# A change to a kernel

A Trainium2 kernel in Tile for eight cores. Each change is traced through the code before it is run; then its result is given, and at the end why.

## The inputs

From the reference program:

~~~python
D_MODEL = 2048
BATCH = 1
SEQ = 512
DEPTH = 1
CHUNK = 64
Q_BLOCK = 128
SB_HEAD_DIM = 64
SB_WIDTH = D_MODEL // 2
SB_HEADS = SB_WIDTH // SB_HEAD_DIM
CONV_GROUP_DIM = 64
CONV_WIDTH = D_MODEL // 4
CONV_GROUPS = CONV_WIDTH // CONV_GROUP_DIM
CONV_KERNEL = 31
SG_HEAD_DIM = 128
SG_WIDTH = D_MODEL // 4
SG_HEADS = SG_WIDTH // SG_HEAD_DIM
SG_CHUNK = 128
D_MIX = SB_WIDTH + CONV_WIDTH + SG_WIDTH
D_IN_PROJ = 3 * SB_WIDTH + 2 * CONV_WIDTH + 2 * SG_WIDTH
D_FF = ((8 * D_MODEL // 3 + 255) // 256) * 256
FFN_CONV_KERNEL = 3
EPS = 1e-6
kernel_name = 'hybrid_sb_conformer_sgmlp_block'
_first_inputs = setup_float32
_narrow_inputs = setup_float32
~~~

The reference program's inputs, by name, type and shape, before any split over the cores:

~~~text
x: bfloat16 [1, 512, 2048]
mix_norm: bfloat16 [1, 2048]
w_in: bfloat16 [1, 2048, 5120]
conv_w: bfloat16 [1, 31, 512]
conv_b: bfloat16 [1, 512]
conv_ln_g: bfloat16 [1, 512]
conv_ln_b: bfloat16 [1, 512]
sg_v_norm: bfloat16 [1, 512]
sg_w: bfloat16 [1, 4, 128, 128]
sg_b: bfloat16 [1, 4, 128]
merge_norm: bfloat16 [1, 2048]
w_out: bfloat16 [1, 2048, 2048]
ffn_norm: bfloat16 [1, 2048]
w_gate: bfloat16 [1, 2048, 5632]
w_up: bfloat16 [1, 2048, 5632]
ffn_conv_w: bfloat16 [1, 3, 5632]
ffn_conv_b: bfloat16 [1, 5632]
w_down: bfloat16 [1, 5632, 2048]
final_norm: bfloat16 [2048]
~~~

## The kernel

This version passes the check below. Parts that the changes do not touch are left out, as marked.

~~~python
from concourse import mybir
import concourse.bass as bass
from contextlib import ExitStack
BF = mybir.dt.bfloat16
F32 = mybir.dt.float32
F32R = mybir.dt.float32r
ACT = mybir.ActivationFunctionType
ALU = mybir.AluOpType
AX = mybir.AxisListType
ET = mybir.EngineType
EPS = 1e-6
KT = 16
CH = 256
PAD = 16
def input_shard_spec():
    a = ("core_a", "core_b", "hbm")
    return {
        "x": (None, a, None),
        "w_gate": (None, None, a),
        "w_up": (None, None, a),
        "w_down": (None, a, None),
        "w_out": (None, None, a),
# ... lines 23 to 30 left out
class Merge:
    LAT = 0.17
    def __init__(self, banks=8):
        self.free = {}
        self.events = {}
        self.chains = []
        self.banks = banks
    def add(self, prio, gen):
        self.chains.append([prio, len(self.chains), gen, 0.0, None, None, None])
# ... lines 40 to 57 left out
    def run(self):
        live = [c for c in self.chains if self._advance(c)]
        while live:
            cand = []
            for c in list(live):
# ... lines 63 to 72 left out
                if step[0] == "X":
                    ts = [max(c[3] + self.LAT, self.free.get(e, 0.0)) for e in "AD"]
                    k = 0 if ts[0] + step[1] <= ts[1] + step[2] else 1
                    cand.append((ts[k], c[0], c[1], c, "AD"[k], step[1 + k]))
                    continue
                if len(step) > 2 and step[2] > self.banks - (c[0] >= 10) * (step[2] > 0):
                    continue
                same = c[5] == "P" and step[0] == "P"
                t = max(c[3] if same else c[3] + self.LAT, self.free.get(step[0], 0.0))
                cand.append((t, c[0], c[1], c, step[0], step[1]))
            if not live:
                break
            assert cand, [(c[0], c[4]) for c in live]
            best = min(cand, key=lambda e: e[:3])
            limit = best[0] + best[5] * (1.0 if best[1] >= 10 and best[4] != "P" else 0.6)
            best = min((e for e in cand if e[4] == best[4] and e[0] <= limit), key=lambda e: (e[1], e[0], e[2]))
            t, c, eng, dur = best[0], best[3], best[4], best[5]
            step = c[4]
# ... lines 91 to 93 left out
            if step[0] == "X":
                c[6] = eng
            elif len(step) > 2:
                self.banks -= step[2]
            if not self._advance(c):
                live.remove(c)
def kernel(tc, ins, outs):
    nc = tc.nc
    out = outs[0]
    V, S, T, G, SY = nc.vector, nc.scalar, nc.tensor, nc.gpsimd, nc.sync
    groups = [list(range(8))]
    S.preload_act_table_set("natural_log_exp_and_others")
    pid = nc.partition_id()
    head = pid // 2
    par = pid % 2
    with tc.sbuf_pool(name="cst", bufs=1) as cp, tc.sbuf_pool(name="wts", bufs=1) as wp, \
            tc.sbuf_pool(name="act", bufs=1) as ap, tc.sbuf_pool(name="tmp", bufs=2) as tp, \
            tc.psum_pool(name="ps", bufs=8) as pp, ExitStack() as late:
        stg = ExitStack()
        sa = stg.enter_context(tc.sbuf_pool(name="sa", bufs=1))
        late.enter_context(tc.manual_schedule(engines={ET.PE, ET.Activation, ET.DVE, ET.Pool, ET.SP}))
        def ps(name, dt=F32, n=512):
            return pp.tile([128, n], dt, name=name, tag="ps")
        x_in, w_in = ins["x"], ins["w_in"]
        xown = sa.tile([128, 1024], BF, name="xown")
        xt = sa.tile([64, 8, 256], BF, name="xt")
        stg0 = sa.tile([16, 128], BF, name="stg0")
        stg1 = sa.tile([36, 64], BF, name="stg1")
        stg2 = sa.tile([4, 128], BF, name="stg2")
        stg3 = sa.tile([24, 128], BF, name="stg3")
        gv = cp.tile([128, 128], BF, name="gv")
        sgb = cp.tile([128, 128], BF, name="sgb")
        sgw = sa.tile([128, 128], BF, name="sgw")
        fg8 = sa.tile([8, 256], BF, name="fg8")
        r_cw, r_cb, r_lg, r_lb, r_mc, NR = 1, 0, 32, 33, 34, 35
        r_fn, r_ms, r_mg = 0, 2, 3
        G.memset(stg3[:], 0.0)
        def ld(out_, in_):
            return SY.dma_start(out=out_, in_=in_)
        def new_w(name):
            return sa.tile([128, KT, 128], BF, name=name)
        def ld_w(w, o, c, n):
            return ld(w[:, :, o:o + n], w_in[0, :, bass.ds(c, n)].rearrange("(k p) c -> p k c", p=128))
        w_cv, w_q, w_k, w_u, w_v, w_vv = (new_w(f"w{i}") for i in range(6))
        fcw, fcb = ins["ffn_conv_w"], ins["ffn_conv_b"]
# ... lines 139 to 146 left out
        ld(stg1[r_mc:r_mc + 1, :], ins["merge_norm"][0:1, bass.ds(pid * 64 + 1024, 64)])
        ld(stg2[r_fn:r_fn + 2, :], ins["ffn_norm"][0].rearrange("(k p) -> k p", p=128))
        ld(sgw[:], ins["sg_w"][0, bass.ds(head, 1), :, :].rearrange("o i j -> (o i) j"))
        ld(stg2[r_ms:r_ms + 1, :], ins["merge_norm"][0:1, bass.ds(pid * 128, 128)])
        ld(stg2[r_mg:r_mg + 1, :], ins["merge_norm"][0:1, bass.ds(head * 128 + 1536, 128)])
        def ld_q(h):
            return ld(w_q[:, 8 * h:8 * h + 8, :], w_in[0, 1024 * h:1024 * h + 1024, bass.ds(pid * 128, 128)].rearrange("(k p) c -> p k c", p=128))
        ld_q(0)
        recent = []
        def bulk(out_, in_):
            d = SY.dma_start(out=out_, in_=in_)
            if len(recent) >= 2:
                tc.add_manual_dep(d.ins, recent[-2].ins.name,
                                  mybir.DependencyInfo(mybir.DependencyClass.Sync, mybir.DependencyReason.DATA),
                                  reason="bound the bulk loads in flight")
            recent.append(d)
            return d
        xo = ap.tile([64, 8, 256], BF, name="xo")
        wo_a = wp.tile([128, 8, 256], BF, name="wo_a")
        wo_b = wp.tile([128, 4, 256], BF, name="wo_b")
        wo_c = wp.tile([128, 4, 256], BF, name="wo_c")
        wo = ins["w_out"]
        wg = [wp.tile([128, KT, n], BF, name=f"wg{i}") for i, n in enumerate((384, 320))]
        wu = [wp.tile([128, KT, n], BF, name=f"wu{i}") for i, n in enumerate((384, 320))]
        def loads():
            yield ("ev", "gate")
            d = ld_q(1)
            tc.add_manual_dep(d.ins, hsent[-1].ins.name,
                              mybir.DependencyInfo(mybir.DependencyClass.Sync, mybir.DependencyReason.DATA),
                              reason="the exchange of h goes first")
            ld_w(w_k, 0, pid * 128 + 1024, 128)
            ld_w(w_u, 0, head * 128 + 4096, 128)
            ld(gv[:], ins["sg_v_norm"][0:1, bass.ds(head * 128, 128)].to_broadcast([128, 128]))
            ld(sgb[:], ins["sg_b"][0, bass.ds(head, 1), :].to_broadcast([128, 128]))
            ld_w(w_v, 0, head * 128 + 4608, 128)
            ld_w(w_vv, 0, pid * 128 + 2048, 128)
            ld(xt[:], x_in[0].rearrange("t (s c) -> t s c", s=8))
            yield ("set", "xo0")
            for k in range(3):
                ld(stg3[5 * k:5 * k + 5, :], fcw[0, k, 0:640].rearrange("(j p) -> j p", p=128))
            ld(stg3[15:18, 0:64], fcw[0, :, 640:704])
            ld(stg3[18:23, :], fcb[0, 0:640].rearrange("(j p) -> j p", p=128))
            ld(stg3[23:24, 0:64], fcb[0:1, 640:704])
            ld(fg8[:], ins["final_norm"].rearrange("(b c) -> b c", c=256))
            bulk(wo_b[:], wo[0, 1024:1536, :].rearrange("(p f) c -> p f c", f=4))
            bulk(wo_c[:], wo[0, 1536:2048, :].rearrange("(k p) c -> p k c", p=128))
            bulk(wo_a[:], wo[0, 0:1024, :].rearrange("(k p) c -> p k c", p=128))
            for i, (c0, n) in enumerate(((0, 384), (384, 320))):
                for w, nm in ((wg, "w_gate"), (wu, "w_up")):
                    for q in range(4):
                        bulk(w[i][:, 4 * q:4 * q + 4, :],
                             ins[nm][0, 512 * q:512 * q + 512, c0:c0 + n].rearrange("(k p) c -> p k c", p=128))
            yield ("set", "loads")
        ident = cp.tile([128, 128], BF, name="ident")
        G.memset(ident[:], 1.0)
        G.affine_select(out=ident[:], in_=ident[:], pattern=[[-1, 128]], compare_op=ALU.is_equal, fill=0.0, base=0, channel_multiplier=1)
        identf = cp.tile([128, 128], F32, name="identf")
        m2c = sa.tile([128, 128], F32, name="m2c")
# ... lines 205 to 207 left out
        epsc = cp.tile([128, 1], F32, name="epsc")
        G.memset(epsc[:], EPS)
        zeroc = cp.tile([128, 1], F32, name="zeroc")
        G.memset(zeroc[:], 0.0)
        m16 = cp.tile([128, 8, 16], F32, name="m16")
        sel = cp.tile([128, 8 * 144], BF, name="sel")
        gT = cp.tile([128, 16], F32, name="gT")
        cc_ = cp.tile([128, 28], F32, name="cc_")
        rsx = cp.tile([128, 2], F32, name="rsx")
        rs2b = [ap.tile([128, CH], F32, name=f"rs2b{c}") for c in range(2)]
        hs = [sa.tile([128, 512], BF, name=f"hs{c}") for c in range(2)]
        hsent = []
        dC0 = ap.tile([128, 8, 516], BF, name="dC0")
        cv_ = cp.tile([128, 36], F32, name="cv_")
        coef = cp.tile([128, 32], F32, name="coef")
        toep = sa.tile([128, 32, 64], BF, name="toep")
        bcen = cp.tile([128, 1], F32, name="bcen")
        sgwT = cp.tile([128, 128], BF, name="sgwT")
        fg = cp.tile([128, 256], F32, name="fg")
        fg2 = cp.tile([128, 256], F32, name="fg2")
        hTs = [ap.tile([128, 8, 512], BF, name=f"hT{c}") for c in range(2)]
        hT = [h[:].rearrange("p r (k t) -> p r k t", k=8) for h in hTs]
        qT = [ap.tile([128, CH], BF, name=f"qT{c}") for c in range(2)]
        kT = [ap.tile([128, CH], BF, name=f"kT{c}") for c in range(2)]
        vv = [ap.tile([128, 2, 128], BF, name=f"vv{c}") for c in range(2)]
        ht = ap.tile([128, PAD + 256], BF, name="ht")
        G.memset(ht[:, 0:PAD], 0.0)
        pS = [ap.tile([128, CH], BF, name=f"pS{c}") for c in range(2)]
        pG = [ap.tile([128, 128], BF, name=f"pG{c}") for c in range(2)]
        pB = [ap.tile([64, CH], BF, name=f"pB{c}") for c in range(2)]
        dS = [ap.tile([128, 8, CH], BF, name=f"dS{c}") for c in range(2)]
        dG = [ap.tile([128, 8, 128], BF, name=f"dG{c}") for c in range(2)]
        dB = [ap.tile([128, 4, CH], BF, name=f"dB{c}") for c in range(2)]
        halo = [ap.tile([128, 6, 2], F32, name=f"halo{c}") for c in range(3)]
        G.memset(halo[0][:], 0.0)
        cstack = [None]
        cc = None
        sems = []
        def open_cc(n, dests):
            nonlocal cc, sems
            if cstack[0] is not None:
                cstack[0].close()
            cstack[0] = ExitStack()
            cc = cstack[0].enter_context(tc.collective(replica_groups=groups, sems=n, shared_outs=dests))
            sems = list(cc.sems)
        def send(out_, src, **kw):
            s = sems.pop(0)
            inc = cc.remote_dma_broadcast_einops(out_, src, remote_sem=s, **kw)
            cc.wait_inc(s, inc, acquire=[out_])
        def rsqrt_(out_, in_, tmp, scale=1.0):
            S.activation(tmp, in_, ACT.Ln, bias=epsc[0:in_.shape[0]], scale=scale)
            S.activation(out_, tmp, ACT.Exp, scale=-0.5)
        def cpy(e, out_, in_, scale=None):
            if e == "A":
                S.activation(out_, in_, ACT.Copy, scale=1.0 if scale is None else scale)
            elif scale is None:
                V.tensor_copy(out_, in_)
            else:
                V.tensor_scalar(out_, in_, scale, None, ALU.mult)
        def mf(n):
            return n / 1950.0
        def mm(n):
            return n / 1950.0
        def col(r):
            return cc_[:, r:r + 1]
        open_cc(10, [d[:] for d in [xo] + hTs + dB + dG + dS + [dC0]])
        neg = cp.tile([128, 128], BF, name="neg")
        G.memset(neg[:], 0.0)
        G.affine_select(out=neg[:], in_=neg[:], pattern=[[1, 128]], compare_op=ALU.is_gt, fill=-1e38, base=0, channel_multiplier=-1)
        trif = sa.tile([128, 128], F32, name="trif")
        G.memset(trif[:], -1.0)
        G.affine_select(out=trif[:], in_=trif[:], pattern=[[-1, 128]], compare_op=ALU.is_ge, fill=0.0, base=0, channel_multiplier=1)
        tri = cp.tile([128, 128], F32R, name="tri")
        negonef = sa.tile([128, 128], F32, name="negonef")
        G.memset(negonef[:], -1.0)
        negone = cp.tile([128, 128], F32R, name="negone")
        ones = cp.tile([128, 128], BF, name="ones")
        G.memset(ones[:], 1.0)
        j128 = cp.tile([128, 128], BF, name="j128")
        G.memset(j128[:], 1.0 / 128)
        bm = cp.tile([128, 128], BF, name="bm")
# ... lines 289 to 291 left out
        cbm = sa.tile([128, 128], F32, name="cbm")
        cmat = sa.tile([128, 64], F32, name="cmat")
        m8 = cp.tile([128, 128], F32, name="m8")
# ... lines 295 to 297 left out
        sel8 = cp.tile([8, 128], BF, name="sel8")
        G.memset(sel8[:], 1.0)
        G.affine_select(out=sel8[:], in_=sel8[:], pattern=[[0, 16], [1, 8]], compare_op=ALU.is_equal, fill=0.0, base=0, channel_multiplier=-1)
        sel16 = cp.tile([8, 128], BF, name="sel16")
        G.memset(sel16[:], 1.0)
        G.affine_select(out=sel16[:], in_=sel16[:], pattern=[[1, 8], [0, 16]], compare_op=ALU.is_equal, fill=0.0, base=0, channel_multiplier=-1)
        def prep():
            yield ("at", 3.9)
            yield ("P", 0.1, 1)
            w = ps("warm", F32, 512)
# ... lines 308 to 318 left out
            V.tensor_copy(identf[:], ident[:])
            V.tensor_tensor(cbm[:], identf[:], bm[:], ALU.subtract)
            V.tensor_tensor(cmat[:], cbm[:, 0:64], cbm[:, 64:128], ALU.add)
            V.memset(coef[:], 0.0)
# ... lines 323 to 342 left out
            for i in (0, 16):
# ... lines 344 to 346 left out
                if i == 0:
                    hsent.append(g)
                    yield ("set", "gate")
            yield ("set", "toep")
            yield ("at", 17.0)
            yield ("P", 0.2, 1)
            p3 = ps("wps", BF, 1024)
# ... lines 354 to 361 left out
            T.transpose(p4[:, 0:4], stg2[:], ident[0:4, 0:4])
            yield ("D", 0.1)
            V.tensor_copy(cc_[:, 0:4], p4[:, 0:4])
            yield ("free", 1)
            yield ("set", "cc")
            yield ("ev", "loads")
            yield ("at", 46.0)
            yield ("P", 0.2, 1)
            p4 = ps("cps", BF, 1024)
            T.transpose(p4[:, 0:24], stg3[:], ident[0:24, 0:24])
            yield ("P", 0.2, 1)
            p5 = ps("fgps")
            T.matmul(p5[:, 0:256], lhsT=sel8[:], rhs=fg8[:], start=True, stop=True)
            yield ("D", 0.1)
            V.tensor_copy(cc_[:, 4:28], p4[:, 0:24])
# ... lines 377 to 382 left out
            p5 = ps("fgps")
            T.matmul(p5[:, 0:256], lhsT=sel16[:], rhs=fg8[:], start=True, stop=True)
            yield ("D", 0.35)
            V.tensor_copy(fg2[:], p5[:, 0:256])
            yield ("free", 1)
            yield ("set", "fg")
            yield ("at", 75.0)
            yield ("D", 0.6)
            V.tensor_reduce(m16[:, 0, :], identf[:].rearrange("p (b t) -> p t b", t=16), AX.X, ALU.add)
            V.tensor_copy(m16[:, 1:8, :], m16[:, 0:1, :].to_broadcast([128, 7, 16]))
            V.memset(sel[:], 0.0)
            V.tensor_copy(sel[:].rearrange("p (b x) -> p b x", x=144)[:, :, 0:16], m16[:])
            yield ("set", "sel")
        def xnorm():
            yield ("at", 3.5)
            yield ("A", 1.0)
            xn = sa.tile([128, 1024], BF, name="xn")
# ... lines 400 to 409 left out
            yield ("D", 0.4)
            V.tensor_scalar(xn[:], xown[:], rsx[:, 1:2], None, ALU.mult)
            yield ("ev", "gT")
            yield ("P", 1.0, 1)
# ... lines 414 to 429 left out
        def harrive(h):
            yield ("ev", f"tx_hs{h}")
            yield ("at", (12.7, 15.7)[h])
            yield ("set", f"hT{h}")
        def xsel(c):
            yield ("ev", "hT1", *(["pu0"] if c else []))
            xs = sa.tile([128, KT, 128], BF, name="xs", tag="xs")
            xs_t[c] = xs
            for h in range(2):
                yield ("D", 0.35)
                V.tensor_copy(xs[:, 8 * h:8 * h + 8, :].rearrange("p k (r t) -> p r k t", r=2), hT[h][:, bass.ds(par * 2 + 4 * c, 2), :, :])
            yield ("set", f"xs{c}")
        def hk(c, k):
            return hT[k // 8][:, 4 * c:4 * c + 4, k % 8, :]
        xs_t = {}
        def acc(p, w, lhs, rhs, n, first=True):
            for k4 in range(0, KT, 4):
                if k4 % 8 == 0:
                    yield ("ev", f"hT{k4 // 8}")
                yield ("P", 4 * mm(n)) if k4 else ("P", 4 * mm(n), 1 if first else 0)
                if k4 == 0 and first:
                    p.append(ps(w))
                for k in range(k4, k4 + 4):
                    T.matmul(p[0][:, 0:n] if first else p[0][:, 128:128 + n],
                             lhsT=lhs(k), rhs=rhs(k), start=k == 0, stop=k == KT - 1)
        def proj(c, w, name):
            p = []
            yield from acc(p, name, lambda k: w[:, k, :], lambda k: hk(c, k), CH)
            return p[0]
        def qkv(c, at):
            yield ("at", at)
            p = yield from proj(c, w_q, "qps")
            yield ("set", f"pq{c}")
            e = yield ("X", 0.36, 0.36)
            cpy(e, qT[c][:], p[:, 0:CH], 0.125)
            yield ("free", 1)
            yield ("set", f"q{c}")
        def kproj(c, at):
            yield ("at", at)
            p = yield from proj(c, w_k, "kps")
            yield ("set", f"pk{c}")
            e = yield ("X", 0.36, 0.36)
            cpy(e, kT[c][:], p[:, 0:CH])
            yield ("free", 1)
            yield ("set", f"k{c}")
        def vproj(c, at):
# ... lines 476 to 480 left out
            vT = tp.tile([128, CH], BF, name="vT", tag="sqb", bufs=3)
# ... lines 482 to 491 left out
        def att_head(c, h, st):
# ... lines 493 to 514 left out
            for b, blk in enumerate(banks):
                o = tot[b]
                yield ("D", 0.12 + o / 960)
                e1 = tp.tile([128, 512], F32, name="e1", tag="e1", bufs=6)
# ... lines 519 to 526 left out
            for b, blk in enumerate(banks):
                o = tot[b]
                yield ("D", 0.12 + o / 960)
                spt = tp.tile([128, 512], F32R, name="spt", tag="e1", bufs=6)
# ... lines 531 to 545 left out
            for b, blk in enumerate(banks):
                o = tot[b]
                yield ("A", 0.16 + o / 1400)
                w_ = tp.tile([128, 512], BF, name="w_", tag="w_", bufs=4)
# ... lines 550 to 563 left out
        def att_tail(c, st):
            yield ("ev", f"av{c}0", f"av{c}1", "cc")
            ops = st["ops"]
            yield ("A", 0.36)
            sq = tp.tile([128, CH], BF, name="asq", tag="sqb", bufs=3)
            S.activation(sq[:], ops[:, 0:CH], ACT.Square)
            yield ("P", mm(CH) + 0.1, 1)
            mps = ps("mps")
            T.matmul(mps[:, 0:CH], lhsT=bm[:], rhs=sq[:], start=True, stop=True)
            rs = tp.tile([128, CH], F32, name="ars", tag="t1", bufs=4)
            yield ("A", 0.85)
            rsqrt_(rs[:], mps[:, 0:CH], rs[:])
            yield ("D", 0.42)
            V.scalar_tensor_tensor(pS[c][:], ops[:, 0:CH], col(r_ms), rs[:], ALU.mult, ALU.mult)
            yield ("free", 2)
            yield ("set", f"pS{c}")
        def conv(c, at):
# ... lines 581 to 584 left out
            e = tp.tile([64, CH], F32, name="ce", tag="t1", bufs=4)
# ... lines 586 to 604 left out
            sq = tp.tile([128, 128], BF, name="csq", tag="csq")
# ... lines 606 to 610 left out
            rs = tp.tile([128, 128], F32, name="crs", tag="crs")
# ... lines 612 to 614 left out
            yn = tp.tile([128, 128], F32, name="cyn", tag="cyn")
            V.scalar_tensor_tensor(yn[:], y[:, 0:128], bcen[:], rs[:], ALU.add, ALU.mult)
            V.tensor_scalar(yn[:], yn[:], cv_[:, r_lg:r_lg + 1], cv_[:, r_lb:r_lb + 1], ALU.mult, ALU.add)
            e2 = tp.tile([128, 128], F32, name="ce2", tag="ce2")
# ... lines 619 to 627 left out
            sq2 = tp.tile([128, 128], BF, name="csq2", tag="csq")
# ... lines 629 to 633 left out
            rs2 = tp.tile([128, 128], F32, name="crs2", tag="crs")
# ... lines 635 to 641 left out
        def sgu(c, at):
# ... lines 643 to 651 left out
            g = tp.tile([128, CH], F32, name="gg", tag="gg", bufs=2)
            e = tp.tile([128, CH], F32, name="ge", tag="t1", bufs=4)
# ... lines 654 to 657 left out
            V.tensor_tensor(g[:], g[:], x, ALU.mult)
            V.tensor_scalar(g[:], g[:], -25.0, None, ALU.max)
            yield ("A", 1.25)
            S.activation(e[:], g[:], ACT.Exp, scale=-1.5957691216057308)
# ... lines 662 to 667 left out
            sq = tp.tile([128, 128], BF, name="gsq", tag="gsq")
            ss = tp.tile([128, 2], F32, name="gss", tag="gss")
            S.activation(sq[:], g[:, 128:256], ACT.Square, accum_out=ss[:, 0:1])
            rsqrt_(ss[:, 1:2], ss[:, 0:1], ss[:, 0:1], 1.0 / 128)
            yield ("D", 0.26)
            vn = tp.tile([128, 128], BF, name="vn", tag="vn")
            V.scalar_tensor_tensor(vn[:], g[:, 128:256], ss[:, 1:2], gv[:], ALU.mult, ALU.mult)
            yield ("ev", "sgwT")
            yield ("P", 0.12, 1)
# ... lines 677 to 679 left out
            y = tp.tile([128, 128], F32, name="gy", tag="gy")
# ... lines 681 to 684 left out
            sq2 = tp.tile([128, 128], BF, name="gsq2", tag="gsq")
# ... lines 686 to 690 left out
            rs = tp.tile([128, 128], F32, name="grs", tag="crs")
            rsqrt_(rs[:], m2[:, 0:128], rs[:])
            yield ("ev", "cc")
            yield ("D", 0.26)
            V.scalar_tensor_tensor(pG[c][:], y[:], col(r_mg), rs[:], ALU.mult, ALU.mult)
            yield ("free", 1)
            yield ("set", f"sg{c}")
        late_t = {"dC": [dC0], "pC": [ap.tile([128, 516], BF, name=f"pC{c}") for c in range(2)],
                  "x1t": [ap.tile([128, 256], F32, name=f"x1t{t}") for t in range(3)],
                  "rs2b": rs2b}
        def switch():
            yield ("ev", "pq1", "pk1", "pv1", "pc1", "pu1", "conv1", "loads", "tx_xo0")
            stg.close()
            sb = late.enter_context(tc.sbuf_pool(name="sb", bufs=1, reuse_waits="tile"))
            L = late_t
            L["act"] = [sb.tile([128, 6, CH], BF, name=f"act{c}") for c in range(2)]
            L["dR"] = [hTs[0][:, :, 256 * t:256 * t + 256] for t in range(2)] + [d[:] for d in dS]
            L["dO"] = [hTs[1][:, :, 256 * t:256 * t + 256] for t in range(2)]
            L["dO"] += [dC0[:, :, 256 * t:256 * t + 256] for t in range(2)]
            L["dC"].append(sb.tile([128, 8, 516], BF, name="dC1"))
            L["wgu"] = sb.tile([128, KT, 128], BF, name="wgu")
            L["pt"] = [sb.tile([128, 2048], BF, name=f"pt{t}") for t in range(2)] * 2
            L["wd"] = [sb.tile([128, 2048], BF, name=f"wd{j}") for j in range(6)]
            G.memset(L["wd"][5][64:128, :], 0.0)
            for c in range(2):
                G.memset(L["act"][c][64:128, 5, :], 0.0)
            yield ("set", "sb")
        def loads2():
            yield ("ev", "upd")
            for j in range(6):
                n = 128 if j < 5 else 64
                d = bulk(late_t["wd"][j][0:n, :], ins["w_down"][0, 128 * j:128 * j + n, :])
                if j == 0:
                    tc.add_manual_dep(d.ins, hsent[-1].ins.name,
                                      mybir.DependencyInfo(mybir.DependencyClass.Sync, mybir.DependencyReason.DATA),
                                      reason="the exchanges go first")
            yield ("set", "wd")
        def comm():
            yield ("set", "cc1")
            yield ("ev", "sb", *[f"tx_{k}{c}" for k in ("hs", "conv", "sg", "pS") for c in range(2)], "tx_pC0", "tx_xo0")
            open_cc(2, [late_t["dC"][1][:], dB[0][:]])
            yield ("set", "cc2")
            yield ("ev", "tx_pC1", "tx_x13", "up05", "wo11")
            open_cc(11, [dC0[:]] + [d[:] for d in hTs + dS])
            yield ("set", "cc3")
        def sender(k, kind, c):
            yield ("ev", f"cc{k}", f"{kind}{c}")
            yield ("G", 0.1)
            tx(kind, c)
            yield ("set", f"tx_{kind}{c}")
        def arrive(kind, c, lat):
            yield ("ev", f"tx_{kind}{c}")
            yield ("lat", lat)
            yield ("set", f"rx_{kind}{c}")
        def tx(kind, c):
            if kind == "hs":
                send(hTs[c][:], hs[c][:], repeat="R p f -> S p R f")
            elif kind == "x1":
                send(dB[0][:, 0, :], dB[1][:, 0, :], rearrange="R (S t) c -> S (R t) c")
            elif kind == "xo":
                send(xo[:], xt[:], rearrange="R t S c -> S t R c")
            elif kind == "conv":
                send(dB[c][:], pB[c][:], repeat="R (a b) t -> S (R a) b t", sizes={"b": 4})
            elif kind == "sg":
                send(dG[c][:], pG[c][:], repeat="R p f -> S p R f")
            elif kind == "pS":
                send(dS[c][:], pS[c][:], repeat="R p f -> S p R f")
            elif kind == "pC":
                send(late_t["dC"][c][:], late_t["pC"][c][:], repeat="R p f -> S p R f")
            elif kind == "pt3":
                send(late_t["dR"][3][:, 2 * c:2 * c + 2, :],
                     late_t["pt"][3][:, 512 * c:512 * c + 512].rearrange("p (b c) -> p b c", c=256),
                     rearrange="R (S t) b c -> S (R t) b c")
            elif kind == "po" and c == 3:
                send(late_t["dO"][c], po_t[c][:], repeat="R (b t) c -> S (t b) R c", sizes={"b": 8})
            elif kind == "pt":
                send(late_t["dR"][c], late_t["pt"][c][:].rearrange("p (b c) -> p b c", c=256),
                     rearrange="R (S t) b c -> S (t b) R c")
            else:
                send(late_t["dO"][c], po_t[c][:], repeat="R p c -> S p R c")
        po_t, fps = {}, {}
        def wout(c):
            L = late_t
            yield ("ev", f"rx_conv{c}", f"rx_sg{c}", "loads")
            pw = []
            for m in range(2):
                cs = slice(128 * m, 128 * m + 128)
                yield ("P", 10 * mm(CH), 1)
                p = ps("wop")
                pv = p[:, 0:CH]
                pw.append(p)
                for t in range(4):
                    T.matmul(p[:, 64 * t:64 * t + 64], lhsT=xo[:, 4 * c + t, cs], rhs=ident[0:64, 0:64],
                             start=t == 0, stop=False, skip_group_check=True)
                for f in range(4):
                    T.matmul(pv, lhsT=wo_b[:, f, cs], rhs=dB[c][:, f, :], start=False, stop=False, skip_group_check=True)
                for h in range(4):
                    T.matmul(pv, lhsT=wo_c[:, h, cs], rhs=dG[c][:, 2 * h:2 * h + 2, :],
                             start=False, stop=False, skip_group_check=True)
            yield ("ev", f"rx_pS{c}")
            for m in range(2):
                cs = slice(128 * m, 128 * m + 128)
                yield ("P", 8 * mm(CH))
                for r in range(8):
                    T.matmul(pw[m][:, 0:CH], lhsT=wo_a[:, r, cs], rhs=dS[c][:, r, :], start=False, stop=r == 7, skip_group_check=True)
                yield ("set", f"wo{c}{m}")
            yield ("lat", -0.6)
            sqs, x1f = [], []
            for m in range(2):
                yield ("A", 0.36)
                sq = tp.tile([128, CH], BF, name="wsq", tag="sqb", bufs=3)
                S.activation(sq[:], pw[m][:, 0:CH], ACT.Square)
                sqs.append(sq)
                yield ("lat", -0.4)
                e = yield ("X", 0.36, 0.36)
                cpy(e, L["pC"][c][:, 256 * m:256 * m + 256], pw[m][:, 0:CH], col(r_fn + m))
            yield ("P", 0.2, 1)
            sp = ps("ssp")
            for t in range(2):
                for m in range(2):
                    T.matmul(sp[:, t:t + 1], lhsT=sqs[m][:, 128 * t:128 * t + 128], rhs=ones[:, 0:1], start=m == 0, stop=m == 1)
            yield ("D", 0.25)
            V.tensor_copy(L["pC"][c][:, 512:514], sp[:, 0:2])
            V.tensor_tensor(L["pC"][c][:, 514:516], sp[:, 0:2], L["pC"][c][:, 512:514], ALU.subtract)
            yield ("free", 1)
            yield ("set", f"pC{c}")
            for m in range(2):
                e = yield ("X", 0.36, 0.36)
                f = tp.tile([128, CH], F32, name="x1f", tag="t1", bufs=4)
                cpy(e, f[:], pw[m][:, 0:CH])
                x1f.append(f)
                yield ("free", 1)
            for t in range(2):
# ... lines 824 to 828 left out
                last = 2 * c + t == 3
                cpy(e, dB[1][:, 0, :] if last else L["x1t"][2 * c + t][:], p[:, 0:256])
                yield ("free", 1)
                yield ("set", "x13" if last else f"x1t{2 * c + t}")
        def scale(c):
            L = late_t
            yield ("ev", f"tx_pC{c}")
            yield ("lat", 4.8)
            ss = tp.tile([128, 2], F32, name="fss", tag="fss")
            yield ("D", 0.15)
            V.tensor_reduce(ss[:], L["dC"][c][:, :, 512:516].rearrange("p r (l t) -> p t r l", l=2), AX.XY, ALU.add)
            yield ("A", 0.4)
            rsqrt_(ss[:], ss[:], ss[:], 1.0 / 2048)
            yield ("D", 0.3)
            dg = tp.tile([128, CH], F32R, name="dg", tag="t1", bufs=4)
            for t in range(2):
                V.tensor_scalar(dg[:, 128 * t:128 * t + 128], identf[:], ss[:, t:t + 1], -1.0, ALU.mult, ALU.mult)
            yield ("P", 0.45, 1)
            p = ps("rsp")
            T.matmul(p[:, 0:CH], lhsT=negone[:], rhs=dg[:], start=True, stop=True)
            yield ("D", 0.36)
            V.tensor_copy(L["rs2b"][c][:], p[:, 0:CH])
            yield ("free", 1)
            yield ("set", f"rs2b{c}")
        def wslice(w, j):
            return w[j // 3], 128 * (j % 3)
        def wgu():
            yield ("ev", "sb")
            yield ("at", 74.0)
            for o, w in ((0, wg), (64, wu)):
                yield ("D", 0.6)
                V.tensor_copy(late_t["wgu"][:, :, o:o + 64], w[1][:, :, 256:320])
            yield ("set", "wgu")
        def up_pe(c):
            L = late_t
            yield ("ev", f"tx_pC{c}")
            yield ("lat", 4.6)
            def hk(k):
                return L["dC"][c][:, k // 2, 256 * (k % 2):256 * (k % 2) + 256]
            for j in range(6):
                if j == 5:
                    yield ("ev", "wgu")
                gu = []
                for w in ((wg, wu) if j < 5 else (None,)):
                    for k4 in range(0, KT, 4):
                        yield ("P", 4 * mf(CH)) if k4 else ("P", 4 * mf(CH), 1)
                        if k4 == 0:
                            gu.append(ps("fps"))
                        for k in range(k4, k4 + 4):
                            if w is None:
                                lhs = L["wgu"][:, k, :]
                            else:
                                wt_, o = wslice(w, j)
                                lhs = wt_[:, k, o:o + 128]
                            T.matmul(gu[-1][:, 0:CH], lhsT=lhs, rhs=hk(k), start=k == 0, stop=k == KT - 1)
                fps[c, j] = gu
                yield ("set", f"up{c}{j}")
        def up_post(c):
            L = late_t
            yield ("ev", f"rs2b{c}", "cf", "sb")
            for j in range(6):
                n = 128 if j < 5 else 64
                yield ("ev", f"up{c}{j}")
                gu = fps[c, j]
                gpv = gu[0][0:n, 0:CH]
                upv = gu[1][:, 0:CH] if j < 5 else gu[0][64:128, 0:CH]
                rs = L["rs2b"][c]
                yield ("D", 0.5)
                gs = tp.tile([128, 2 + CH], F32, name="gs", tag="gs", bufs=3)
                V.tensor_copy(gs[0:n, 0:2], halo[c][0:n, j, :])
                g = V.tensor_tensor(gs[0:n, 2:2 + CH], gpv, rs[0:n, :], ALU.mult)
                if c == 0 and j == 1:
                    hsent.append(g)
                    yield ("set", "upd")
                yield ("A", 0.31)
                fw = [5 * k + j if j < 5 else 15 + k for k in range(3)]
                fw = [cc_[0:n, 4 + r:5 + r] for r in fw]
                cv = tp.tile([128, CH], F32, name="cv", tag="cv", bufs=2)
                S.activation(cv[0:n, :], gs[0:n, 2:2 + CH], ACT.Identity,
                             bias=cc_[0:n, 22 + j:23 + j], scale=fw[2])
                yield ("lat", -0.45)
                yield ("D", 0.4)
                V.tensor_copy(halo[c + 1][0:n, j, :], gs[0:n, CH:CH + 2])
                u = tp.tile([128, CH], F32, name="fu", tag="fu", bufs=2)
                V.tensor_tensor(u[0:n, :], upv, rs[64 if n == 64 else 0:128, :], ALU.mult)
                yield ("free", len(gu))
                yield ("D", 0.9)
                for k in (1, 0):
                    V.scalar_tensor_tensor(cv[0:n, :], gs[0:n, k:k + CH], fw[k], cv[0:n, :], ALU.mult, ALU.add)
                e = gs[0:n, 0:CH]
                V.tensor_scalar(e, cv[0:n, :], -40.0, None, ALU.max)
                yield ("A", 1.0)
                S.activation(e, e, ACT.Exp, scale=-1.0)
                S.activation(e, e, ACT.Ln, bias=1.0)
                S.activation(e, e, ACT.Exp, scale=-1.0)
                yield ("lat", -1.0)
                yield ("D", 0.3)
                V.tensor_tensor(u[0:n, :], u[0:n, :], cv[0:n, :], ALU.mult)
                yield ("lat", 0.6)
                yield ("D", 0.3)
                V.tensor_tensor(L["act"][c][0:n, j, :], u[0:n, :], e, ALU.mult)
            yield ("set", f"act{c}")
        def down(t):
            L = late_t
# ... lines 933 to 950 left out
        def down_post(t):
            L = late_t
# ... lines 953 to 970 left out
        def final(t):
            L = late_t
            if t < 3:
                yield ("ev", f"tx_pt{t}")
                yield ("lat", 1.9)
                p = tp.tile([128, 256], F32, name="rsum", tag="fu", bufs=2)
# ... lines 977 to 979 left out
            else:
                yield ("ev", "sel", "tx_x13", "dq30")
                yield ("P", mf(256), 1)
                p = ps("rps")
                T.matmul(p[:, 0:256], lhsT=ident[:], rhs=dB[0][:, 0, :], start=True, stop=False)
                for b in range(8):
                    if b % 2 == 0:
                        yield ("ev", f"tx_pt3{b // 2}", "dq33")
                        yield ("lat", 0.5 if b < 6 else 1.8)
                        yield ("P", 2 * mf(256))
                    T.matmul(p[:, 0:256], lhsT=sel[:, 128 * b:128 * b + 128], rhs=L["dR"][t][:, b, :], start=False, stop=b == 7)
            yield ("ev", "fg")
            sq = tp.tile([128, 256], BF, name="osq", tag="sqb", bufs=3)
            ss = tp.tile([128, 2], F32, name="oss", tag="oss")
            yield ("A", 0.5)
            S.activation(sq[:], p[:, 0:256], ACT.Square, accum_out=ss[:, 0:1])
            yield ("P", 0.1, 1)
            p2 = ps("rp2")
            T.matmul(p2[:, 0:1], lhsT=m8[:] if t < 3 else m16[:].rearrange("p b t -> p (b t)"), rhs=ss[:, 0:1], start=True, stop=True)
            yield ("A", 0.4)
            rsqrt_(ss[:, 1:2], p2[:, 0:1], ss[:, 1:2], 1.0 / 2048)
            po = tp.tile([128, 256], BF, name="po", tag="po")
            po_t[t] = po
            yield ("D", 0.4)
            V.scalar_tensor_tensor(po[:], p[:, 0:256], ss[:, 1:2], (fg if t < 3 else fg2)[:], ALU.mult, ALU.mult)
            yield ("free", 1 if t < 3 else 2)
            yield ("set", f"po{t}")
            yield ("ev", f"tx_po{t}")
            yield ("lat", 3.5)
            yield ("S", 0.1)
            SY.dma_start(
                out=out[0, 128 * t:128 * t + 128, :].rearrange("(r t) (b c) -> (t b) r c", r=8, c=256),
                in_=L["dO"][t])
            yield ("set", f"st{t}")
        mg = Merge()
        mg.add(0, prep())
        mg.add(0, xnorm())
        for c in range(2):
# ... lines 1018 to 1020 left out
            mg.add(pr - 1, xsel(c))
            mg.add(pr, conv(c, 9.4))
            mg.add(pr, qkv(c, 12.3))
            mg.add(pr, kproj(c, 20.5))
            mg.add(pr, sgu(c, 27.0))
            mg.add(pr, vproj(c, 29.6))
            for h in range(2):
                mg.add(pr, att_head(c, h, st))
            mg.add(pr, att_tail(c, st))
        mg.add(0, comm())
        for k, kind, cs in ((1, "hs", (0, 1)), (1, "xo", (0,)), (1, "conv", (0, 1)), (1, "sg", (0, 1)), (1, "pS", (0, 1)), (1, "pC", (0,)), (2, "pC", (1,)), (2, "x1", (3,)),
                            (3, "pt", (0, 1, 2)), (3, "pt3", range(4)), (3, "po", range(4))):
            for c in cs:
                mg.add(0, sender(k, kind, c))
        for c in range(2):
            for kind, lat in (("conv", 4.5), ("sg", 4.5), ("pS", 4.8)):
                mg.add(0, arrive(kind, c, lat))
        mg.add(0, loads())
        mg.add(0, loads2())
        mg.add(0, switch())
        mg.add(2, wout(0))
        mg.add(14, wout(1))
        mg.add(20, wgu())
        for c in range(2):
            mg.add(9, scale(c))
# ... lines 1046 to 1055 left out
~~~

## The check

Each version is built for the chip and then run in the instruction-level simulator with its race detector on. The run must end, and the outputs must be finite and agree with the reference within bounds. A version can fail by a data race, a semaphore race, a deadlock, NaN or inf, wrong values, a read of memory that it has not written, or a refusal by the build. The simulator fills memory that was never written with NaN and refuses most reads of bytes that still belong to an earlier tile. Tile gives a tile its slot at its first write; tiles of one tag take their slots in the order in which the code first writes them, while other ready work may be reordered; a deadlock over slots is found when the kernel is built.

## Change 1, to the kernel above

~~~diff
--- before.py
+++ after.py
@@ -120,11 +120,11 @@
         stg0 = sa.tile([16, 128], BF, name="stg0")
         stg1 = sa.tile([36, 64], BF, name="stg1")
         stg2 = sa.tile([4, 128], BF, name="stg2")
-        stg3 = sa.tile([24, 128], BF, name="stg3")
+        stg3 = cp.tile([24, 128], BF, name="stg3")
         gv = cp.tile([128, 128], BF, name="gv")
         sgb = cp.tile([128, 128], BF, name="sgb")
         sgw = sa.tile([128, 128], BF, name="sgw")
-        fg8 = sa.tile([8, 256], BF, name="fg8")
+        fg8 = cp.tile([8, 256], BF, name="fg8")
         r_cw, r_cb, r_lg, r_lb, r_mc, NR = 1, 0, 32, 33, 34, 35
         r_fn, r_ms, r_mg = 0, 2, 3
         G.memset(stg3[:], 0.0)
@@ -217,7 +217,9 @@
         rs2b = [ap.tile([128, CH], F32, name=f"rs2b{c}") for c in range(2)]
         hs = [sa.tile([128, 512], BF, name=f"hs{c}") for c in range(2)]
         hsent = []
-        dC0 = ap.tile([128, 8, 516], BF, name="dC0")
+        dC0 = [ap.tile([128, 8, 256], BF, name=f"dC0{m}") for m in range(2)]
+        dCs = [ap.tile([128, 8, 4], BF, name=f"dCs{c}") for c in range(2)]
+        pCs = [ap.tile([128, 4], BF, name=f"pCs{c}") for c in range(2)]
         cv_ = cp.tile([128, 36], F32, name="cv_")
         coef = cp.tile([128, 32], F32, name="coef")
         toep = sa.tile([128, 32, 64], BF, name="toep")
@@ -270,7 +272,7 @@
             return n / 1950.0
         def col(r):
             return cc_[:, r:r + 1]
-        open_cc(10, [d[:] for d in [xo] + hTs + dB + dG + dS + [dC0]])
+        open_cc(12, [d[:] for d in [xo] + hTs + dB + dG + dS + dC0 + [dCs[0]]])
         neg = cp.tile([128, 128], BF, name="neg")
         G.memset(neg[:], 0.0)
         G.affine_select(out=neg[:], in_=neg[:], pattern=[[1, 128]], compare_op=ALU.is_gt, fill=-1e38, base=0, channel_multiplier=-1)
@@ -365,7 +367,7 @@
             yield ("free", 1)
             yield ("set", "cc")
             yield ("ev", "loads")
-            yield ("at", 46.0)
+            yield ("at", 60.0)
             yield ("P", 0.2, 1)
             p4 = ps("cps", BF, 1024)
             T.transpose(p4[:, 0:24], stg3[:], ident[0:24, 0:24])
@@ -695,7 +697,7 @@
             V.scalar_tensor_tensor(pG[c][:], y[:], col(r_mg), rs[:], ALU.mult, ALU.mult)
             yield ("free", 1)
             yield ("set", f"sg{c}")
-        late_t = {"dC": [dC0], "pC": [ap.tile([128, 516], BF, name=f"pC{c}") for c in range(2)],
+        late_t = {"dC": [dC0], "pC": [[ap.tile([128, 256], BF, name=f"pC{c}{m}") for m in range(2)] for c in range(2)],
                   "x1t": [ap.tile([128, 256], F32, name=f"x1t{t}") for t in range(3)],
                   "rs2b": rs2b}
         def switch():
@@ -706,8 +708,8 @@
             L["act"] = [sb.tile([128, 6, CH], BF, name=f"act{c}") for c in range(2)]
             L["dR"] = [hTs[0][:, :, 256 * t:256 * t + 256] for t in range(2)] + [d[:] for d in dS]
             L["dO"] = [hTs[1][:, :, 256 * t:256 * t + 256] for t in range(2)]
-            L["dO"] += [dC0[:, :, 256 * t:256 * t + 256] for t in range(2)]
-            L["dC"].append(sb.tile([128, 8, 516], BF, name="dC1"))
+            L["dO"] += [d[:] for d in dC0]
+            L["dC"].append([sb.tile([128, 8, 256], BF, name=f"dC1{m}") for m in range(2)])
             L["wgu"] = sb.tile([128, KT, 128], BF, name="wgu")
             L["pt"] = [sb.tile([128, 2048], BF, name=f"pt{t}") for t in range(2)] * 2
             L["wd"] = [sb.tile([128, 2048], BF, name=f"wd{j}") for j in range(6)]
@@ -727,11 +729,11 @@
             yield ("set", "wd")
         def comm():
             yield ("set", "cc1")
-            yield ("ev", "sb", *[f"tx_{k}{c}" for k in ("hs", "conv", "sg", "pS") for c in range(2)], "tx_pC0", "tx_xo0")
-            open_cc(2, [late_t["dC"][1][:], dB[0][:]])
+            yield ("ev", "sb", *[f"tx_{k}{c}" for k in ("hs", "conv", "sg", "pS") for c in range(2)], "tx_pCs0", "tx_pCb0", "tx_xo0")
+            open_cc(4, [d[:] for d in late_t["dC"][1] + [dCs[1], dB[0]]])
             yield ("set", "cc2")
-            yield ("ev", "tx_pC1", "tx_x13", "up05", "wo11")
-            open_cc(11, [dC0[:]] + [d[:] for d in hTs + dS])
+            yield ("ev", "tx_pCs1", "tx_pCb1", "tx_x13", "up05", "wo11")
+            open_cc(11, [d[:] for d in dC0 + hTs + dS])
             yield ("set", "cc3")
         def sender(k, kind, c):
             yield ("ev", f"cc{k}", f"{kind}{c}")
@@ -755,8 +757,11 @@
                 send(dG[c][:], pG[c][:], repeat="R p f -> S p R f")
             elif kind == "pS":
                 send(dS[c][:], pS[c][:], repeat="R p f -> S p R f")
-            elif kind == "pC":
-                send(late_t["dC"][c][:], late_t["pC"][c][:], repeat="R p f -> S p R f")
+            elif kind in ("pCa", "pCb"):
+                m = kind == "pCb"
+                send(late_t["dC"][c][m][:], late_t["pC"][c][m][:], repeat="R p f -> S p R f")
+            elif kind == "pCs":
+                send(dCs[c][:], pCs[c][:], repeat="R p f -> S p R f")
             elif kind == "pt3":
                 send(late_t["dR"][3][:, 2 * c:2 * c + 2, :],
                      late_t["pt"][3][:, 512 * c:512 * c + 512].rearrange("p (b c) -> p b c", c=256),
@@ -803,17 +808,18 @@
                 sqs.append(sq)
                 yield ("lat", -0.4)
                 e = yield ("X", 0.36, 0.36)
-                cpy(e, L["pC"][c][:, 256 * m:256 * m + 256], pw[m][:, 0:CH], col(r_fn + m))
+                cpy(e, L["pC"][c][m][:], pw[m][:, 0:CH], col(r_fn + m))
+                yield ("set", f"pC{'ab'[m]}{c}")
             yield ("P", 0.2, 1)
             sp = ps("ssp")
             for t in range(2):
                 for m in range(2):
                     T.matmul(sp[:, t:t + 1], lhsT=sqs[m][:, 128 * t:128 * t + 128], rhs=ones[:, 0:1], start=m == 0, stop=m == 1)
             yield ("D", 0.25)
-            V.tensor_copy(L["pC"][c][:, 512:514], sp[:, 0:2])
-            V.tensor_tensor(L["pC"][c][:, 514:516], sp[:, 0:2], L["pC"][c][:, 512:514], ALU.subtract)
-            yield ("free", 1)
-            yield ("set", f"pC{c}")
+            V.tensor_copy(pCs[c][:, 0:2], sp[:, 0:2])
+            V.tensor_tensor(pCs[c][:, 2:4], sp[:, 0:2], pCs[c][:, 0:2], ALU.subtract)
+            yield ("free", 1)
+            yield ("set", f"pCs{c}")
             for m in range(2):
                 e = yield ("X", 0.36, 0.36)
                 f = tp.tile([128, CH], F32, name="x1f", tag="t1", bufs=4)
@@ -832,11 +838,11 @@
                 yield ("set", "x13" if last else f"x1t{2 * c + t}")
         def scale(c):
             L = late_t
-            yield ("ev", f"tx_pC{c}")
-            yield ("lat", 4.8)
+            yield ("ev", f"tx_pCs{c}")
+            yield ("lat", 3.6)
             ss = tp.tile([128, 2], F32, name="fss", tag="fss")
             yield ("D", 0.15)
-            V.tensor_reduce(ss[:], L["dC"][c][:, :, 512:516].rearrange("p r (l t) -> p t r l", l=2), AX.XY, ALU.add)
+            V.tensor_reduce(ss[:], dCs[c][:].rearrange("p r (l t) -> p t r l", l=2), AX.XY, ALU.add)
             yield ("A", 0.4)
             rsqrt_(ss[:], ss[:], ss[:], 1.0 / 2048)
             yield ("D", 0.3)
@@ -861,26 +867,31 @@
             yield ("set", "wgu")
         def up_pe(c):
             L = late_t
-            yield ("ev", f"tx_pC{c}")
-            yield ("lat", 4.6)
+            yield ("ev", f"rx_pCa{c}")
             def hk(k):
-                return L["dC"][c][:, k // 2, 256 * (k % 2):256 * (k % 2) + 256]
+                return L["dC"][c][k % 2][:, k // 2, :]
             for j in range(6):
                 if j == 5:
                     yield ("ev", "wgu")
                 gu = []
-                for w in ((wg, wu) if j < 5 else (None,)):
-                    for k4 in range(0, KT, 4):
-                        yield ("P", 4 * mf(CH)) if k4 else ("P", 4 * mf(CH), 1)
-                        if k4 == 0:
-                            gu.append(ps("fps"))
-                        for k in range(k4, k4 + 4):
-                            if w is None:
-                                lhs = L["wgu"][:, k, :]
-                            else:
-                                wt_, o = wslice(w, j)
-                                lhs = wt_[:, k, o:o + 128]
-                            T.matmul(gu[-1][:, 0:CH], lhsT=lhs, rhs=hk(k), start=k == 0, stop=k == KT - 1)
+                ws = (wg, wu) if j < 5 else (None,)
+                ks = list(range(0, KT, 2)) + list(range(1, KT, 2))
+                order = [(wi, k4) for k4 in range(0, KT, 4) for wi in range(len(ws))] if j == 0 else \
+                    [(wi, k4) for wi in range(len(ws)) for k4 in range(0, KT, 4)]
+                for wi, k4 in order:
+                    w = ws[wi]
+                    if j == 0 and k4 == 8 and wi == 0:
+                        yield ("ev", f"rx_pCb{c}")
+                    yield ("P", 4 * mf(CH)) if k4 else ("P", 4 * mf(CH), 1)
+                    if k4 == 0:
+                        gu.append(ps("fps"))
+                    for k in ks[k4:k4 + 4]:
+                        if w is None:
+                            lhs = L["wgu"][:, k, :]
+                        else:
+                            wt_, o = wslice(w, j)
+                            lhs = wt_[:, k, o:o + 128]
+                        T.matmul(gu[wi][:, 0:CH], lhsT=lhs, rhs=hk(k), start=k == 0, stop=k == KT - 1)
                 fps[c, j] = gu
                 yield ("set", f"up{c}{j}")
         def up_post(c):
@@ -1028,12 +1039,12 @@
                 mg.add(pr, att_head(c, h, st))
             mg.add(pr, att_tail(c, st))
         mg.add(0, comm())
-        for k, kind, cs in ((1, "hs", (0, 1)), (1, "xo", (0,)), (1, "conv", (0, 1)), (1, "sg", (0, 1)), (1, "pS", (0, 1)), (1, "pC", (0,)), (2, "pC", (1,)), (2, "x1", (3,)),
+        for k, kind, cs in ((1, "hs", (0, 1)), (1, "xo", (0,)), (1, "conv", (0, 1)), (1, "sg", (0, 1)), (1, "pS", (0, 1)), (1, "pCa", (0,)), (1, "pCb", (0,)), (1, "pCs", (0,)), (2, "pCa", (1,)), (2, "pCb", (1,)), (2, "pCs", (1,)), (2, "x1", (3,)),
                             (3, "pt", (0, 1, 2)), (3, "pt3", range(4)), (3, "po", range(4))):
             for c in cs:
                 mg.add(0, sender(k, kind, c))
         for c in range(2):
-            for kind, lat in (("conv", 4.5), ("sg", 4.5), ("pS", 4.8)):
+            for kind, lat in (("conv", 4.5), ("sg", 4.5), ("pS", 4.8), ("pCa", 3.4), ("pCb", 4.2)):
                 mg.add(0, arrive(kind, c, lat))
         mg.add(0, loads())
         mg.add(0, loads2())
~~~

### Trace

1. The hunks, in order.
 - `stg3` and `fg8` move from pool `sa` to `cp`.
 - `dC0` splits into two [128, 8, 256] tiles. New tiles `dCs` ([128, 8, 4], two) and `pCs` ([128, 4], two) go in `ap`.
 - The first `open_cc` takes 12 semaphores and a new destination list.
 - The second `at` in `prep` goes from 46.0 to 60.0.
 - `late_t["pC"]` becomes two halves per chunk, and `dO` and `dC1` follow the split.
 - `comm` waits on new names and opens 4, then 11.
 - `tx` gets the kinds `pCa`, `pCb` and `pCs`.
 - `wout` writes the halves and `pCs`.
 - `scale` reads `dCs`.
 - `up_pe` reorders k and interleaves two groups at j = 0.
 - The sender list gains the new kinds, and the `arrive` list gains `pCa` and `pCb`.

2. Semaphore counts. Each `send` does `sems.pop(0)`.
 - Stage 1: hs 2, xo 1, conv 2, sg 2, pS 2, pCa0, pCb0, pCs0. That is 12, against `open_cc(12, ...)`.
 - Stage 2: pCa1, pCb1, pCs1, x13. That is 4.
 - Stage 3: pt 3, pt3 4, po 4. That is 11.
 
 Every send has a semaphore of its own and none is left over.

3. Does stage 1 close before `pCa0` is sent? `comm` lists `"tx_pCs0", "tx_pCb0"` but not `tx_pCa0`. In `wout` the m = 0 pass sets `pCa0` before the m = 1 pass sets `pCb0`. Both senders are priority 0 on "G", and pCa is added first. The pick is `min(..., key=lambda e: (e[1], e[0], e[2]))`. If G is free, pCa has the earlier time; if G is busy, the times tie and the lower chain index wins. So pCa0 is sent first, and `tx_pCb0` implies it. The same holds for chunk 1 when both halves are waiting for `cc2`. The missing name is covered by that key.

4. Destinations. Stage 1 sends to `xo`, `hTs`, `dB`, `dG`, `dS`, both `dC0` tiles and `dCs[0]`, all in the list. Stage 2 sends to both `dC1` tiles, `dCs[1]` and `dB[0]`: `late_t["dC"][1] + [dCs[1], dB[0]]` names all four. Stage 3 writes `dR` (in `hTs`, `dS`) and `dO` (in `hTs[1]`, `dC0`); the list is `dC0 + hTs + dS`. Complete.

5. Can a stage 3 write to `dC0` meet a reader of chunk 0? `comm` waits on `up05` before it opens stage 3, and `up05` follows the last matmul reading `dC0`. The statistics, formerly read by `scale(0)` from `dC0`, now sit in `dCs[0]`, which stage 3 does not touch. The overlap is smaller than before.

6. Contents of the halves. Old index: `k // 2, 256 * (k % 2)`. New: `dC[c][k % 2][:, k // 2, :]`. Half m of core r is still feature block 2r + m. The copy writes all 256 columns of `pC[c][m]` and the send moves [128, 256] into [128, 8, 256]. `kind == "pCb"` gives a bool, which indexes the list as 0 or 1. Values are unchanged.

7. Statistics. `pCs[c][:, 0:2]` gets the rounded sums and `2:4` the residues, so all four columns are written. `rearrange("p r (l t) -> p t r l", l=2)` on [128, 8, 4] gives [128, 2, 8, 2], and XY reduces to `ss` [128, 2]. The old layout had l, t in the same order. The `tensor_tensor` has one PSUM input, `sp`, and one in SBUF, which the Trainium skill's page "PSUM — Partial Sum Buffer" permits for VectorE.

8. The 8-byte rows of the `pCs` send. Eight senders write neighbouring 8-byte pieces of one 64-byte row. "DMA: Bandwidth & Descriptors" in the Trainium skill warns of read-modify-write below 512 B; does one sender's piece erase another's? The page gives that figure as the minimum transfer for line rate and does not say that plain copies lose neighbouring bytes; the loss it describes is for accumulating DMAs. The pieces name disjoint bytes. A residual doubt, without a printed line that turns it into a fault.

9. Matmul groups in `up_pe`. `ks` is 0, 2, ..., 14, 1, 3, ..., 15. `start=k == 0` is the first entry and `stop=k == KT - 1` the last.
 - At j = 0 the order is (0,0), (1,0), (0,4), (1,4), (0,8), (1,8), (0,12), (1,12). Both `gu` tiles are appended in their k4 = 0 trips, in index order.
 - At j = 3 the order is all of `wg`, then all of `wu`; `gu[1]` exists before its use.
 - At j = 5, `ws = (None,)` and `gu[0]` alone is used.
 
 The two open groups at j = 0 are separate `ps` tiles, each [128, 512] fp32 and so a whole bank. One group's start cannot clear the other's bits.

10. Are the reads traced after the sends? Even k reads half 0, after `rx_pCa`, which follows `tx_pCa`. Odd k starts at k4 = 8, where `yield ("ev", f"rx_pCb{c}")` comes first; the wi = 1 trip and later j follow in the same chain. `arrive` is added for both kinds and both c. The send's `acquire=[out_]` ties each reader to its own arrival. `scale` waits on `tx_pCs{c}`.

11. Moving `prep` to 60. `stg.close()` in `switch` does not wait for the transposes of `stg3` and `fg8`, so in `sa` they could be read after release. Both are now in `cp`. `ident`, `sel8` and `sel16` are in `cp` too. Lines 377 to 382 are left out.

12. Could banks run out, since `up_post` waits on `cf` while `up_pe` holds banks? One j takes 32 × 256/1950 = 4.2 us and two banks, so three j's hold six after about 12.6 us. `prep` needs two banks at priority 0, and `up_pe` stops at j = 5 for `wgu`, set after 74. Exhaustion before 60 would need `up_pe` to start near 47. `_advance` and part of the chain list are left out, so this cannot be closed exactly; nothing printed puts it that early.

13. Space in the `sb` phase, bytes per partition, printed tiles.
 - Old: `cst` 9,940, `wts` 53,248, `act` 58,624, `tmp` 37,960, `sb` 51,264, in all 211,036.
 - New: `cst` +768; `act` −64 (dC0) +128 (dCs) +16 (pCs) −16 (pC) = +64; `sb` −64. Total 211,804.
 
 Rounding small tiles up to 32 bytes gives about 212,256. The Trainium skill's "SBUF — State Buffer" gives roughly 208 KiB usable, about 212,800 bytes. About 550 bytes remain, unless an unprinted tile takes them. The `sa` phase does not grow.

14. Weighing. Counts, contents and ordering all agree, and no fault is certain on any schedule. What remains is possible only: the tight space, the banks around time 60, and the 8-byte sends. The riskiest new access is the odd-k read of `dC[c][1]` at j = 0, closed by `yield ("ev", f"rx_pCb{c}")` and `acquire=[out_]`. The forecast is a pass.

Verdict before the run: it passes the check (chance of passing: 80 in 100).

### Result

The version passed the check.

## Why change 1 passed

A near version deadlocked:

~~~text
concourse.bass_interp.DeadlockException: Deadlock detected!
Core 0, ins I-894, BassTilePoolBoundary (release boundary of pool sa) from kernel.py::705 deadlocked waiting for instruction I-1099, InstMatmult from kernel.py::373 to complete in instruction I-894
Core 0, ins I-894, BassTilePoolBoundary (release boundary of pool sa) from kernel.py::705 deadlocked waiting for instruction I-1101, InstMatmult from kernel.py::376 to complete in instruction I-894
Core 0, ins I-894, BassTilePoolBoundary (release boundary of pool sa) from kernel.py::705 deadlocked waiting for instruction I-1113, InstMatmult from kernel.py::386 to complete in instruction I-894
[cut]
~~~

From that version to this one:

~~~diff
--- before.py
+++ after.py
@@ -121,9 +121,9 @@
         stg1 = sa.tile([36, 64], BF, name="stg1")
         stg2 = sa.tile([4, 128], BF, name="stg2")
-        stg3 = sa.tile([24, 128], BF, name="stg3")
+        stg3 = cp.tile([24, 128], BF, name="stg3")
         gv = cp.tile([128, 128], BF, name="gv")
         sgb = cp.tile([128, 128], BF, name="sgb")
         sgw = sa.tile([128, 128], BF, name="sgw")
-        fg8 = sa.tile([8, 256], BF, name="fg8")
+        fg8 = cp.tile([8, 256], BF, name="fg8")
         r_cw, r_cb, r_lg, r_lb, r_mc, NR = 1, 0, 32, 33, 34, 35
         r_fn, r_ms, r_mg = 0, 2, 3
~~~

The place most easily broken is the move of the part of `prep` that waits for `"loads"` from `yield ("at", 46.0)` to `yield ("at", 60.0)`. After it come one transpose reading `stg3` and two matmuls reading `fg8`. `switch` calls `stg.close()` on events that include `"loads"` but nothing set after those reads.

The near version kept both tiles in `sa`. Its message has I-894, the release boundary of `sa`, waiting for I-1099, I-1101 and I-1113. All three are `InstMatmult` with higher ids, so they were traced after the boundary. The rule comes from the message: the release waits for the pool's accessors, here including ones traced later. `manual_schedule` fixes the order of PE and of Pool, so the cycle closes if PE work ahead of those three needs something that waits on the boundary, directly or through a Pool send queued behind the memsets of `sb` tiles in `switch`. The printed part of the message does not name that half.

The version that passes differs only in `stg3 = cp.tile(...)` and `fg8 = cp.tile(...)`. `cp` is not closed by `stg.close()`, so the boundary no longer depends on these reads. In the original kernel both tiles sat in `sa` too; the 46.0 start likely put the reads ahead of `stg.close()`. The exact order is not run here, because `_advance` is left out.

The trace in hindsight. Step 11 found the deciding lines but gave a wrong cause: "does not wait for the transposes of `stg3` and `fg8`, so in `sa` they could be read after release". In the printed lines the near run's boundary does wait for those reads, one transpose of `stg3` and two matmuls on `fg8` (which is not transposed), and the fault is a deadlock.

The other counts hold: 12, 4 and 11 sends, and 211,804 bytes, or 212,256 after rounding.

Two smaller steps were false. Step 13 says "The `sa` phase does not grow": the 768 bytes only move from `sa` to `cst`, but `act` adds 64 bytes in that phase too. Step 1 calls 46.0 the second `at` in `prep`; it is the third printed one, after 3.9 and 17.0.

The pass settles the space doubt for the build and the bank doubt of step 12. It settles the 8-byte sends of step 8 for the simulator only; a chip was not run. Step 12 rested on `_advance` and left-out chains, and step 3 leaned on `_advance` as well.

To carry over. When a change delays reads of tiles in a pool that is closed midway under a manual schedule, check whether those reads are still traced before the close. If they are not, check that their tiles live in a pool that stays open.
